# A change to a kernel

A Trainium2 kernel in Tile. Each change is traced through the code before it is run; then its result is given, and at the end why.

## The inputs

From the reference program:

~~~python
D_MODEL = 1024
BATCH = 1
SEQ = 512
DEPTH = 1
DEC_BATCH = 8
DEC_SEQ = 1
PAST_LEN = 4096
PAGE_SIZE = 128
N_RET_HEADS = 4
RET_DK = 256
RET_DV = 512
RET_QK = N_RET_HEADS * RET_DK
RET_V = N_RET_HEADS * RET_DV
CHUNK = 128
ROPE_BASE = 10000.0
CONV_CH = D_MODEL
CONV_WIDTH = 31
CONV_STATE = CONV_WIDTH - 1
D_FF = -(-(8 * D_MODEL) // (3 * 256)) * 256
EPS = 1e-6
SPLITS = [RET_QK, RET_QK, RET_V, RET_V, CONV_CH, CONV_CH, D_MODEL, D_MODEL]
D_IN = sum(SPLITS)
SPLIT_IDX = [int(v) for v in np.cumsum(SPLITS)[:-1]]
kernel_name = "retention_conformer_parallel_decoder_step"
_first_inputs = setup_inputs
_narrow_inputs = setup_inputs
~~~

The reference program's inputs, by name, type and shape:

~~~text
x_prompt: float32 [1, 512, 1024]
x_sample: float32 [8, 1, 1024]
c_prompt: float32 [1, 1024]
c_sample: float32 [8, 1024]
state_ret: float32 [1, 8, 4, 256, 512]
state_conv: float32 [1, 8, 30, 1024]
w_in: float32 [1, 1024, 10240]
w_ada: float32 [1, 1024, 6144]
b_ada: float32 [1, 6144]
g_pre1: float32 [1, 1024]
g_post1: float32 [1, 1024]
g_pre2: float32 [1, 1024]
g_post2: float32 [1, 1024]
conv_w: float32 [1, 31, 1024]
conv_b: float32 [1, 1024]
conv_ln_g: float32 [1, 1024]
conv_ln_b: float32 [1, 1024]
w_conv_out: float32 [1, 1024, 1024]
ret_gn_g: float32 [1, 2048]
w_ret_out: float32 [1, 2048, 1024]
w_out: float32 [1, 1024, 1024]
w_ffn_gate: float32 [1, 1024, 2816]
w_ffn_up: float32 [1, 1024, 2816]
w_ffn_down: float32 [1, 2816, 1024]
~~~

## The kernel

This version passes the check below. Parts that the changes do not touch are left out, as marked.

~~~python
from collections import deque
import numpy as np
import concourse.bass as bass
import concourse.tile as tile
from concourse import mybir
F32 = mybir.dt.float32
F32R = mybir.dt.float32r
I32 = mybir.dt.int32
AF = mybir.ActivationFunctionType
ALU = mybir.AluOpType
AX = mybir.AxisListType
PSUM = bass.MemoryType.PSUM
DRAM = bass.MemoryType.DRAM
P = 128
D = 1024
KT = 8
L = 512
NB = 8
T = L + NB
HT = T // 2
NH = 4
DK = 256
DV = 512
CW = 31
CS = CW - 1
DFF = 2816
NF = DFF // P
PAST = 4096
EPS = 1e-6
MAGIC = float(0x5F3759DF)
T4_BUFS = 44
T2_BUFS = 7
DMA_AHEAD = 2
SPLIT_AHEAD = 8000.0
V_PRE1, V_POST1, V_PRE2, V_POST2, V_CB, V_LNG, V_LNB = (8 * i for i in range(7))
V_GN = 56
V_BADA = 72
V_CW = 120
V_GDEC = 368
V_COLS = 384
C_ONE = 128
C_SEL = 256
C_COLS = 265
def log_gamma():
    f = np.float32
    return np.log(f(1.0) - np.exp(np.linspace(np.log(f(1.0 / 32.0)), np.log(f(1.0 / 512.0)), NH, dtype=f)))
LOG_GAMMA = log_gamma()
GAMMA = [float(np.exp(np.float32(v))) for v in LOG_GAMMA]
class Item:
    after = None
    def __init__(self, pe, post=None, pieces=(), cost=0.0, pre=None):
        self.pe, self.post, self.pieces, self.cost, self.pre = pe, post, list(pieces), cost, pre
class Piece:
    def __init__(self, k, src, shape, split=True):
        self.k, self.src, self.shape, self.want_split = k, src, list(shape), split
        self.raw = self.hi = self.lo = None
    def load(self):
        self.raw = self.k.t4(self.shape)
        self.k.nc.sync.dma_start(self.raw, self.src)
    def split(self):
        if self.want_split:
            self.hi, self.lo = self.k.split(self.raw, self.shape, late=self.k.late_w)
            self.raw = None
class Ctx:
    def __init__(self, tc, pools):
        self.tc, self.nc = tc, tc.nc
        self.big, self.mid, self.small, self.acc, self.ps, self.dram = pools
        self.n = 0
        self.dve_t = 0.0
        self.pe_t = 0.0
        self.hq, self.lq = deque(), deque()
        self.late, self.late_w = [], []
    def _t(self, pool, shape, dt, tag):
        self.n += 1
        return pool.tile(list(shape), dt, tag=tag, name=f"{tag}_{self.n}")
    def t4(self, shape, dt=F32):
        return self._t(self.big, shape, dt, "T4")
    def t2(self, shape, dt=F32):
        return self._t(self.mid, shape, dt, "T2")
    def sm(self, shape, tag, dt=F32):
        return self._t(self.small, shape, dt, tag)
    def pacc(self):
        return self._t(self.acc, [P, 2, 512], F32, "acc")
    def pps(self):
        return self._t(self.ps, [P, 512], F32, "ps")
    def _n(self, ap):
        n = 1
        for s in ap.shape[1:]:
            n *= s
        return n
    def dve(self, ap, rate=0.96, extra=0.0):
        self.dve_t += self._n(ap) / rate + 75 + extra
    def tt(self, out, a, b, op):
        self.dve(out)
        self.nc.vector.tensor_tensor(out=out, in0=a, in1=b, op=op)
    def add(self, out, a, b):
        self.tt(out, a, b, ALU.add)
    def sub(self, out, a, b):
        self.tt(out, a, b, ALU.subtract)
    def mul(self, out, a, b):
        self.tt(out, a, b, ALU.mult)
    def stt(self, out, a, s, b, op0, op1):
        self.dve(out, extra=40)
        self.nc.vector.scalar_tensor_tensor(out=out, in0=a, scalar=s, in1=b, op0=op0, op1=op1)
    def ts(self, out, a, s1, s2, op0, op1=None):
        self.dve(out, rate=1.92, extra=60)
        if op1 is None:
            self.nc.vector.tensor_scalar(out, a, s1, None, op0=op0)
        else:
            self.nc.vector.tensor_scalar(out, a, s1, s2, op0=op0, op1=op1)
    def act(self, out, a, func, bias=None, scale=None):
        kw = {}
        if bias is not None:
            kw["bias"] = bias
        if scale is not None:
            kw["scale"] = scale
        self.nc.scalar.activation(out, a, func, **kw)
    def copy(self, out, a):
        self.nc.scalar.copy(out, a)
    def split(self, raw, shape, tiles=None, late=None):
        if tiles is None:
            tiles = (self.t4(shape, F32R), self.t4(shape, F32R))
        hi, lo = tiles
        self.copy(hi, raw)
        if late is None:
            late = self.late
        late.append(lambda: self.sub(lo, raw, hi.bitcast(F32)))
        return hi, lo
    def settle(self, q):
        while q:
            q.pop(0)()
    def rsqrt(self, m, alloc):
        i1 = alloc(I32)
        self.ts(i1, m.bitcast(I32), 1, None, ALU.logical_shift_right)
        y = alloc(F32)
        self.ts(y.bitcast(I32), i1, -1.0, MAGIC, ALU.mult, ALU.add)
        a = alloc(F32)
        for _ in range(3):
            self.mul(a, y, y)
            self.stt(a, a, -0.5, m, ALU.mult, ALU.mult)
            self.stt(y, a, 1.5, y, ALU.add, ALU.mult)
        return y
    def rsqrt_small(self, ps_ap, n, c):
        m = self.sm([P, 8], "rs_m")[:n, :c]
        self.ts(m, ps_ap, 1.0 / D, EPS, ALU.mult, ALU.add)
        cnt = [0]
        def al(dt):
            cnt[0] += 1
            return self.sm([P, 8], f"rs_{cnt[0]}", dt)[:n, :c]
        return self.rsqrt(m, al)
    def mm(self, out, w, x, start, stop):
        self.nc.tensor.matmul(out, lhsT=w, rhs=x, start=start, stop=stop)
    def task(self, q, cost, fn, tag=None):
        q.append((cost, fn, tag))
    def flush(self, q, tag):
        while any(t[2] == tag for t in q):
            q.popleft()[1]()
    def background(self):
        while True:
            q = self.hq if self.hq else self.lq
            if not q or self.dve_t + (0 if q is self.hq else q[0][0]) > self.pe_t:
                return
            q.popleft()[1]()
            self.settle(self.late)
    def run(self, items, dma_ahead, split_ahead):
        pieces, first = [], {}
        for i, it in enumerate(items):
            for p in it.pieces:
                if p not in first:
                    first[p] = len(pieces)
                    pieces.append(p)
        loaded = done = 0
        tops = [max([first[p] for p in it.pieces], default=-1) + 1 for it in items]
        top = 0
        for i, it in enumerate(items):
            top = max(top, tops[i])
            want = max(top, max(tops[i:i + 2]))
            t, j = 0.0, i + 1
            while j < len(items) and t < split_ahead:
                if tops[j]:
                    want = max(want, min(tops[j], top + 3))
                t += items[j].cost
                j += 1
            while loaded < min(len(pieces), want + dma_ahead):
                pieces[loaded].load()
                loaded += 1
            fresh = done < tops[i]
            while done < min(len(pieces), want):
                pieces[done].split()
                done += 1
# ... lines 191 to 203 left out
            self.dve_t = max(self.dve_t, self.pe_t - 2000.0)
            if self.late and not self.late_w and self.lq:
                self.lq.popleft()[1]()
            self.settle(self.late_w)
            self.settle(self.late)
def layer_body(tc, ins, outs):
    nc = tc.nc
    with tc.tile_pool(name="big", bufs=T4_BUFS) as big, tc.tile_pool(name="mid", bufs=T2_BUFS) as mid, \
            tc.tile_pool(name="small", bufs=1) as small, \
            tc.tile_pool(name="acc", bufs=2, space=PSUM) as acc, \
            tc.tile_pool(name="ps", bufs=4, space=PSUM) as ps, \
            tc.tile_pool(name="dram", bufs=1, space=DRAM) as dram, tc.manual_schedule():
        emit(Ctx(tc, (big, mid, small, acc, ps, dram)), ins, outs)
def halves(ap2d):
    return ap2d.rearrange("p (a b) -> p a b", a=2)
def emit(k, ins, outs):
# ... lines 220 to 231 left out
    X = []
# ... lines 233 to 237 left out
    def ada_src(blk, i):
        return ins["w_ada"][blk, i]
    def ada_finish(blk, src, ncol):
        def pe():
            t = k.pps()
            pe.t = t
            for m in range(4):
                nc.tensor.transpose(t[:, m * 32:m * 32 + ncol], src()[:ncol, m * P:(m + 1) * P], ident[:ncol, :ncol])
        def post():
            o = blk * 4
            v = pe.t.rearrange("p (a b) -> p a b", b=32)[:, 0:4, :]
            bias = vec[:, V_BADA + o:V_BADA + o + 4].unsqueeze(2).to_broadcast([P, 4, 9])
            if ncol == 18:
                r = k.sm([P, 4, 9], "ada_r")
                add(r, v[:, :, 9:18], bias)
                v, bias = r, v
                add(mod[:, o:o + 4, :], v, bias[:, :, 0:9])
            else:
                add(mod[:, o:o + 4, :], v[:, :, 0:9], bias)
        return Item(pe, post, cost=450)
    def ada_item(blk, native=False):
        pcs = [Piece(k, ada_src(blk, i), [P, 2, 512], split=not native) for i in range(4)]
        box = {}
        def post():
            e = k.t2([P, 512])
            n = 9 if native else 18
            k.copy(e[:n, :], box["ps"][:n, :])
            box["e"] = e
        def step(i):
            def pe():
                if i == 0:
                    box["ps"] = k.pps()
                t = box["ps"]
                pc = pcs[i]
                for c in range(2):
                    kt = 2 * i + c
                    if native:
                        k.mm(t[:9, :], cs32[:, kt, :], pc.raw[:, c, :], kt == 0, kt == KT - 1)
                    else:
                        k.mm(t[:18, :], cs[:, kt, :], pc.hi[:, c, :], kt == 0, False)
                        k.mm(t[:18, :], cs[:, kt, :], pc.lo[:, c, :], False, kt == KT - 1)
            return Item(pe, post if i == 3 else None, [pcs[i]], 1720 if native else 870)
        return [step(i) for i in range(4)] + [ada_finish(blk, lambda: box["e"], 9 if native else 18)]
    def fold(t, n, out=None):
        o = out if out is not None else k.t2([P, n])
        add(o, t[:, 0, :], t[:, 1, :])
        return o
    def chunks(n):
        return (104, [104 * i for i in range(5)]) if n == T else (87, [0, 87, 173])
    def token_sums(srcs, n, dst):
        def pe():
            t = k.pps()
            box[dst] = t
            w, starts = chunks(n)
            ss = srcs()
            for c, o in enumerate(starts):
                for i, q in enumerate(ss):
                    k.mm(t[:w, c:c + 1], q[:, o:o + w], ones[:, 0:1], i == 0, i == len(ss) - 1)
        return pe
    def token_rsqrt(n, src, dst, q, tag):
        w, starts = chunks(n)
        def f():
            box[dst] = k.rsqrt_small(box[src][:w, :len(starts)], w, len(starts))
        k.task(q, 1200, f, tag=tag)
    def token_bcast(n, src, dst):
        w, starts = chunks(n)
        def pe():
            t = k.pps() if n == HT else k.pacc().rearrange("p a b -> p (a b)")
            box[dst] = t
            for c, o in enumerate(starts):
                k.mm(t[:, (o if n == HT else P * c):][:, :w], box[src][:, c:c + 1].to_broadcast([w, P]),
                     ident[:w, :w], True, True)
        return pe
    def wide(name):
        r = k.t2([P, T])
        k.copy(r.rearrange("p (c i) -> p c i", c=5), box[name][:, :5 * P].rearrange("p (c i) -> p c i", c=5)[:, :, :104])
        return r
# ... lines 315 to 328 left out
    def col_sum_pe(src, dst, scale_cost=0):
        def pe():
            t = k.pacc()
            box[dst] = t
            for a in range(2):
                k.mm(t[:, a, :HT], ones, box[src][:, a * HT:(a + 1) * HT], True, True)
        return pe
    def x_stats_post():
        token_rsqrt(T, "xs", "xr", k.hq, "xr")
    AM = k.sm([P, KT, 9], "AM")
    def scale_of(dst, gcol, mcol):
        g = vec[:, gcol:gcol + 8].unsqueeze(2).to_broadcast([P, KT, 9])
        k.stt(dst, mod[:, mcol:mcol + 8, :], 1.0, g, ALU.add, ALU.mult)
    H = []
    def scale_x(ps):
        r = box["r"]
        for p in ps:
            xs = X[p][:, :, L:T]
            mul(xs, xs, AM[:, 2 * p:2 * p + 2, 1:9])
            for s in range(2):
                k.stt(X[p][:, s, 0:L], X[p][:, s, 0:L], AM[:, 2 * p + s, 0:1], r[:, 0:L], ALU.mult, ALU.mult)
            mul(xs, xs, r[:, L:T].unsqueeze(1).to_broadcast([P, 2, NB]))
# ... lines 351 to 366 left out
    def xin(S, kt, a):
        hi, lo = S[kt // 2]
        c = slice(a * HT, (a + 1) * HT)
        return hi[:, kt % 2, c], lo[:, kt % 2, c]
# ... lines 371 to 385 left out
    def gemm(src, S, post, n=KT, sides=(0, 1), piece=None):
        pc = piece or Piece(k, src, [P, n, P])
        holder = {}
        pe = gemm_pe(lambda kt: (pc.hi[:, kt, :], pc.lo[:, kt, :]), n, S, holder, sides)
        it = Item(pe, lambda: post(holder["t"]), [pc], n * 3 * 111 * len(sides))
        it.parts = lambda c: [Item(gemm_pe(lambda kt: (pc.hi[:, kt, :], pc.lo[:, kt, :]), n, S, holder, sides, a, b),
                                   it.post if b == n else None, [pc], (b - a) * 3 * 111 * len(sides))
                              for a, b in ((0, c), (c, n))]
        return it
    def win(col):
        return ins["w_in"][col]
    def pv(t):
        return t[:, :, :HT]
    items = []
# ... lines 400 to 413 left out
        def go(i):
            def f():
                mul(h2[i], h2[i], w[:, 15 * i:15 * i + 15].unsqueeze(3).to_broadcast([P, 15, KT, NB]))
            return f
        def rd(i):
            def f():
                k.dve(h2[i])
                nc.vector.tensor_reduce(out=scv if i == 0 else red, in_=h2[i].rearrange("p t k b -> p k b t"),
                                        op=ALU.add, axis=AX.X)
                if i == 1:
                    add(scv, scv, red)
                    add(scv, scv, vec[:, V_CB:V_CB + 8].unsqueeze(2).to_broadcast([P, KT, NB]))
            return f
# ... lines 427 to 431 left out
        def wcol(s, sh):
            c = V_CW + (2 * p + s) * CW + CS - sh
            return vec[:, c:c + 1]
        def first():
            conv[p] = k.t4([P, 2, T])
            c, g = conv[p], glu[p]
            for s in range(2):
                j = 2 * p + s
                k.ts(c[:, s, 0:L], g[:, s, 0:L], wcol(s, 0), vec[:, V_CB + j:V_CB + j + 1], ALU.mult, ALU.add)
                k.stt(c[:, s, L:T], g[:, s, L:T], wcol(s, 0), scv[:, j, :], ALU.mult, ALU.add)
        def tap(sh):
            def f():
                c, g = conv[p], glu[p]
                for s in range(2):
                    k.stt(c[:, s, sh:L], g[:, s, 0:L - sh], wcol(s, sh), c[:, s, sh:L], ALU.mult, ALU.add)
                if sh == CW - 1:
                    del glu[p]
            return f
# ... lines 450 to 452 left out
        def total():
            if p == 0:
                box["lt"] = k.t2([P, T])
                add(box["lt"], conv[0][:, 0, :], conv[0][:, 1, :])
                return
            for s in range(2):
                add(box["lt"], box["lt"], conv[p][:, s, :])
            if p == 3:
                box["lns"] = box["lt"]
# ... lines 462 to 464 left out
        def post_a(t, j=j):
            g = k.t2([P, T])
            k.act(halves(g), pv(t), AF.Sigmoid)
            box["sig"] = g
# ... lines 469 to 503 left out
            def post0(t, nm=nm):
                raw = k.t4([P, 2, T])
                tb = k.t2([P, T])
                mul(halves(raw[:, 0, :]), pv(t), cos)
                mul(halves(tb), pv(t), sin)
                d[nm + "raw"], d[nm + "tb"] = raw, tb
# ... lines 510 to 528 left out
        def pe():
            t, u = k.pps(), k.pps()
            d["rows_ps"], d["qk_ps"] = t, u
            for i, nm in enumerate(("qraw", "kraw")):
                for dt in range(2):
                    nc.tensor.transpose(t[:NB, i * DK + dt * P:i * DK + (dt + 1) * P], d[nm][:, dt, L:T], ident)
            k.mm(u[:, 0:NB], ones, d["qkp"], True, True)
        def post():
            r = k.t2([P, 512])
            k.copy(r[:NB, :], d["rows_ps"][:NB, :])
            nc.gpsimd.dma_start(qk_rows[h], r[:NB, :].rearrange("b (i d) -> b i d", i=2))
            q16 = k.sm([P, NB], "qk16")
            k.ts(q16, d["qk_ps"][:, 0:NB], 1.0 / 16.0, None, ALU.mult)
            d["qk16"] = q16
        return Item(pe, post, cost=900)
    def bcast_rows(h, i, g):
        t = k.t4([P, 4, DK])
        nc.gpsimd.dma_start(t, qk_rows[h][4 * g:4 * g + 4, i, :].unsqueeze(0).to_broadcast([P, 4, DK]))
        return t
# ... lines 548 to 550 left out
        def load(b):
            if b % 4 == 0:
                d["qb", b // 4] = bcast_rows(h, 0, b // 4)
            s0[b] = k.t4([P, 4, DK])
            nc.gpsimd.dma_start(s0[b], ins["sret"][h, b])
        def go(b):
            def f():
                if b + 2 < NB:
                    load(b + 2)
                for vt in range(4):
                    junk = k.t2([P, DK])
                    k.dve_t += 345
                    nc.vector.tensor_tensor_reduce(out=junk, in0=s0[b][:, vt, :], in1=d["qb", b // 4][:, b % 4, :],
                                                   op0=ALU.mult, op1=ALU.add, scale=1.0, scalar=0.0,
                                                   accum_out=d["y0"][:, vt, b:b + 1])
                del s0[b]
            return f
        def total():
            t = k.sm([P, 4, NB], "sg_t")
            mul(t, vsm[:, h], d["qk16"].unsqueeze(1).to_broadcast([P, 4, NB]))
            y = k.sm([P, 4, NB], "sg_y")
            k.stt(y, d["y0"], GAMMA[h] / 16.0, t, ALU.mult, ALU.add)
            d["sy"] = y
        def start():
            d["y0"] = k.sm([P, 4, NB], "y0")
            load(0)
            load(1)
        def queue():
            for b in range(NB):
                k.task(k.hq, 1400, go(b))
            k.task(k.hq, 300, total, tag=f"y0_{h}")
        return Item(start), Item(queue)
    def vb(ap):
        return ap.rearrange("p v b -> p b v")
    def sample_gn1(h):
        d = hd[h]
        def pe():
            u = k.pps()
            d["sps"] = u
            k.mm(u[:, 0:4 * NB], ones, d["sy"].rearrange("p v b -> p (v b)"), True, True)
        def post():
            red = k.sm([P, NB], "sg_r")
            k.dve_t += 120
            nc.vector.tensor_reduce(out=red, in_=vb(d["sps"][:, 0:4 * NB].rearrange("p (v b) -> p v b", v=4)),
                                    op=ALU.add, axis=AX.X)
            k.stt(d["sy"], red.unsqueeze(1).to_broadcast([P, 4, NB]), -1.0 / DV, d["sy"], ALU.mult, ALU.add)
            sq = k.sm([P, 4, NB], "sg_t")
            mul(sq, d["sy"], d["sy"])
            d["ssq"] = sq
# ... lines 600 to 602 left out
        def pe():
            u = k.pps()
            d["sps"] = u
            k.mm(u[:, 0:4 * NB], ones, d["ssq"].rearrange("p v b -> p (v b)"), True, True)
# ... lines 607 to 613 left out
            def al(dt):
                cnt[0] += 1
                return k.sm([P, NB], f"sg_n{cnt[0]}", dt)
# ... lines 617 to 625 left out
            def post(t, vt=vt):
                if vt % 2 == 0:
                    d["v"][vt // 2] = k.t4([P, 2, T])
                v = d["v"][vt // 2]
                k.copy(halves(v[:, vt % 2, :]), pv(t))
                k.copy(vsm[:, h, vt, :], v[:, vt % 2, L:T])
# ... lines 632 to 635 left out
        def pe():
            d["kt_ps"] = [k.pps(), k.pps()]
            for jt in range(4):
                t = d["kt_ps"][jt // 2]
                for dt in range(2):
                    c = (jt % 2) * DK + dt * P
                    nc.tensor.transpose(t[:, c:c + P], d["kraw"][:, dt, jt * P:(jt + 1) * P], ident)
        def post():
            hi, lo = k.t4([P, 4, DK], F32R), k.t4([P, 4, DK], F32R)
            for jt in range(4):
                src = d["kt_ps"][jt // 2][:, (jt % 2) * DK:(jt % 2 + 1) * DK]
                g = vec[:, V_GDEC + 4 * h + jt:V_GDEC + 4 * h + jt + 1]
                k.act(hi[:, jt, :], src, AF.Copy, scale=g)
                k.late.append(lambda jt=jt, src=src, g=g: k.stt(lo[:, jt, :], src, g, hi[:, jt, :].bitcast(F32),
                                                                ALU.mult, ALU.subtract))
            d["kd"] = (hi, lo)
# ... lines 652 to 656 left out
        def pre():
            d["D"] = k.t2([P, L])
            nc.gpsimd.dma_start(d["D"], ins["decay"][h])
# ... lines 660 to 662 left out
            def pe(jt=jt, i0=i0):
                t = k.pps()
                d["s_ps"] = t
                kh, kl = d["k"]
                qh, ql = d["q"]
                n = L - i0
                j = slice(jt * P, (jt + 1) * P)
                for dt in range(2):
                    k.mm(t[:, :n], kh[:, dt, j], qh[:, dt, i0:L], dt == 0, False)
                    k.mm(t[:, :n], kh[:, dt, j], ql[:, dt, i0:L], False, False)
                    k.mm(t[:, :n], kl[:, dt, j], qh[:, dt, i0:L], False, dt == 1)
            def post(jt=jt, o=o):
                n = L - jt * P
                if jt % 2 == 0:
                    d["P"][jt // 2] = (k.t4([P, 2, L], F32R), k.t4([P, 2, L], F32R))
                hi, lo = d["P"][jt // 2]
                r = k.t2([P, L])
                mul(r[:, :n], d["s_ps"][:, o:o + n], d["D"][:, :n])
                c = slice(jt * P, L)
                k.split(r[:, :n], None, (hi[:, jt % 2, c], lo[:, jt % 2, c]))
# ... lines 683 to 689 left out
            def pe(jt=jt):
                t = k.pps()
                d["v_ps"] = t
                for vt in range(4):
                    nc.tensor.transpose(t[:, vt * P:(vt + 1) * P], d["v"][vt // 2][:, vt % 2, jt * P:(jt + 1) * P],
                                        ident)
            def post(jt=jt):
                if jt % 2 == 0:
                    d["V"][jt // 2] = (k.t4([P, 2, DV], F32R), k.t4([P, 2, DV], F32R))
                hi, lo = d["V"][jt // 2]
                k.split(d["v_ps"], None, (hi[:, jt % 2, :], lo[:, jt % 2, :]))
            res.append(Item(pe, post, cost=440))
        return res
    def head_g(h):
        d = hd[h]
        d["g"] = {}
        res = []
        for vt in range(4):
            def post(t, vt=vt):
                if vt % 2 == 0:
                    d["g"][vt // 2] = k.t4([P, 2, T])
                k.act(halves(d["g"][vt // 2][:, vt % 2, :]), pv(t), AF.Silu)
            res.append(gemm(win(32 + 4 * h + vt), H, post))
        return res
    def head_y(h):
        d = hd[h]
        d["y"] = {}
        d["y_ps"] = {}
        res = []
        mv = k.sm([P, 4, 2], "gn_mv")
        for it in range(4):
            def pe(it=it):
                t = k.pps()
                d["y_ps"][it] = t
                c = slice(it * P, (it + 1) * P)
                for jt in range(it + 1):
                    ph, pl = d["P"][jt // 2]
                    vh, vl = d["V"][jt // 2]
                    s = jt % 2
                    k.mm(t, ph[:, s, c], vh[:, s, :], jt == 0, False)
                    k.mm(t, ph[:, s, c], vl[:, s, :], False, False)
                    k.mm(t, pl[:, s, c], vh[:, s, :], False, jt == it)
            def post(it=it):
                st = k.sm([P, 6], "gn_st")
                k.dve_t += 700
                nc.vector.bn_stats(st, d["y_ps"][it])
                nc.vector.bn_aggr(mv[:, it, :], st)
                if it < 3:
                    return
                m = k.sm([P, 4], "gn_m")
                k.ts(m, mv[:, :, 1], EPS, None, ALU.add)
                cnt = [0]
                def al(dt):
                    cnt[0] += 1
                    return k.sm([P, 4], f"gn_n{cnt[0]}", dt)
                r = k.rsqrt(m, al)
                nb = k.sm([P, 4], "gn_b")
                k.stt(nb, mv[:, :, 0], -1.0, r, ALU.mult, ALU.mult)
                for i in range(4):
                    if i % 2 == 0:
                        d["y"][i // 2] = k.t4([P, 2, DV])
                    k.act(d["y"][i // 2][:, i % 2, :], d["y_ps"][i], AF.Identity, bias=nb[:, i:i + 1],
                          scale=r[:, i:i + 1])
            res.append(Item(pe, post, cost=3 * (it + 1) * 216))
        return res
    def head_state(h):
        d = hd[h]
        def pe():
            t = k.pacc()
            d["st_ps"] = t
            kh, kl = d["kd"]
            for dt in range(2):
                c = slice(dt * P, (dt + 1) * P)
                for jt in range(4):
                    vh, vl = d["V"][jt // 2]
                    s = jt % 2
                    k.mm(t[:, dt, :], kh[:, jt, c], vh[:, s, :], jt == 0, False)
                    k.mm(t[:, dt, :], kh[:, jt, c], vl[:, s, :], False, False)
                    k.mm(t[:, dt, :], kl[:, jt, c], vh[:, s, :], False, jt == 3)
        def post():
            s = k.t4([P, 2, DV])
            k.copy(s, d["st_ps"])
            nc.gpsimd.dma_start(outs["ret_p"][h].rearrange("t p v -> p t v"), s)
        return Item(pe, post, cost=5200)
    def head_yt(h):
        d = hd[h]
        d["gated"] = []
        res = []
        for vt in range(4):
            def pe(vt=vt):
                t = k.pps()
                d["yt_ps"] = t
                for it in range(4):
                    nc.tensor.transpose(t[:, it * P:(it + 1) * P], d["y"][it // 2][:, it % 2, vt * P:(vt + 1) * P],
                                        ident)
            def post(vt=vt):
                g = d["g"][vt // 2]
                s = vt % 2
                gn = vec[:, V_GN + 4 * h + vt:V_GN + 4 * h + vt + 1]
                k.stt(g[:, s, 0:L], d["yt_ps"], gn, g[:, s, 0:L], ALU.mult, ALU.mult)
                mul(g[:, s, L:T], g[:, s, L:T], d["sy"][:, vt, :])
                if s == 1:
                    d["gated"].append(k.split(g, [P, 2, T]))
            res.append(Item(pe, post, cost=440))
        return res
    def head_out(h):
        d = hd[h]
        res = []
        for i in range(4):
            pc = Piece(k, ins["w_ret_out"][h, i], [P, 2, 4, P])
            for s in range(2):
                m = 2 * i + s
                holder = {}
                def pe(pc=pc, s=s, holder=holder):
                    gemm_pe(lambda kt: (pc.hi[:, s, kt, :], pc.lo[:, s, kt, :]), 4, d["gated"], holder)()
                def post(m=m, holder=holder):
                    if h == 0:
                        if m % 2 == 0:
                            retacc[m // 2] = k.t4([P, 2, T])
                        k.copy(halves(retacc[m // 2][:, m % 2, :]), pv(holder["t"]))
                    else:
                        r = halves(retacc[m // 2][:, m % 2, :])
                        add(r, pv(holder["t"]), r)
                res.append(Item(pe, post, [pc], 4 * 6 * 111))
        return res
    def ln_mean():
        def post():
            m = k.t2([P, T])
            k.ts(halves(m), pv(box["lm"]), 1.0 / D, None, ALU.mult)
            sq = {}
            def f(p):
                sub(conv[p], conv[p], m.unsqueeze(1).to_broadcast([P, 2, T]))
                sq[p] = k.t4([P, 2, T])
                k.act(sq[p], conv[p], AF.Square)
            def g(p):
                add(sq[0], sq[0], sq.pop(p))
            def fin():
                box["lnv"] = fold(sq[0], T)
            for fn, p in ((f, 0), (f, 1), (f, 2), (g, 1), (f, 3), (g, 2), (g, 3)):
                k.task(k.lq, 1150, lambda fn=fn, p=p: fn(p))
            k.task(k.lq, 620, fin, tag="lnv")
        return Item(col_sum_pe("lns", "lm"), post, cost=870, pre=lambda: k.flush(k.lq, "conv"))
    CO = []
    def ln_var():
        def post():
            b = {}
            b["r"] = wide("lb")
            def f(ps):
                for p in ps:
                    mul(conv[p], conv[p], b["r"].unsqueeze(1).to_broadcast([P, 2, T]))
                for p in ps:
                    for s in range(2):
                        kt = 2 * p + s
                        c = conv[p][:, s, :]
                        k.act(c, c, AF.Silu, bias=vec[:, V_LNB + kt:V_LNB + kt + 1],
                              scale=vec[:, V_LNG + kt:V_LNG + kt + 1])
            later = []
            def g(p):
                CO.append(k.split(conv.pop(p), [P, 2, T], late=later))
            def last(p):
                later.pop(0)()
            k.task(k.lq, 2300, lambda: f((0, 1)))
            k.task(k.lq, 0, lambda: g(0))
            k.task(k.lq, 0, lambda: g(1))
            k.task(k.lq, 1150, lambda: last(0))
            k.task(k.lq, 1150, lambda: last(1))
            k.task(k.lq, 2300, lambda: f((2, 3)))
            k.task(k.lq, 0, lambda: g(2))
            k.task(k.lq, 0, lambda: g(3))
            k.task(k.lq, 1150, lambda: last(2))
            k.task(k.lq, 1150, lambda: last(3), tag="co")
        return [Item(token_sums(lambda: [box["lnv"]], T, "lv"), lambda: token_rsqrt(T, "lv", "lr", k.hq, "lr"),
                     cost=1100, pre=lambda: k.flush(k.lq, "lnv")),
                Item(token_bcast(T, "lr", "lb"), post, cost=1100, pre=lambda: k.flush(k.hq, "lr"))]
    def interleave(*seqs):
        out = []
        for grp in zip(*seqs):
            for g in grp:
                out += g if isinstance(g, list) else [g]
        return out
    for h in range(NH):
        kq, vs, gs = head_kq(h), head_v(h), head_g(h)
        y0a, y0b = sample_y0(h)
        if h == 0:
            items += kq + vs[:1] + [head_rows(h), y0a] + vs[1:3] + [y0b] + vs[3:]
        else:
            yt, ro = head_yt(h - 1), head_out(h - 1)
            items += [kq[0], sample_gn1(h - 1), kq[1], kq[2], sample_gn2(h - 1), kq[3], yt[0], yt[1], vs[0], yt[2],
                      yt[3]]
            items += [vs[1], head_rows(h), y0a, vs[2]] + ro[:4] + [vs[3], y0b] + ro[4:]
        sc, vt = head_scores(h), head_vt(h)
        items += [head_kt(h), sc[0], sc[1], gs[0], sc[2], sc[3], gs[1], vt[0], vt[1], gs[2], vt[2], vt[3], gs[3]]
        if h == 3:
            items.append(ln_mean())
        items += head_y(h)
        items.append(head_state(h))
    def state_unit(h, b):
        box2 = {}
        def go():
            s0, kb = box2["s0"], box["kb", h, b // 4]
            kv = k.t4([P, 4, DK])
            for vt in range(4):
                k.act(kv[:, vt, :], kb[:, b % 4, :], AF.Copy, scale=vsm[:, h, vt, b:b + 1])
            def fin():
                k.stt(s0, s0, GAMMA[h], kv, ALU.mult, ALU.add)
                nc.gpsimd.dma_start(outs["ret_s"][h, b], s0)
            k.late.append(fin)
        def load():
            if b % 4 == 0:
                box["kb", h, b // 4] = bcast_rows(h, 1, b // 4)
            box2["s0"] = k.t4([P, 4, DK])
            nc.gpsimd.dma_start(box2["s0"], ins["sret"][h, b])
        return load, go
    us = [state_unit(h, b) for h in range(NH) for b in range(NB)]
    ns = [0]
    def with_states(seq, limit, step=1):
        out = []
        start = ns[0]
        def state_item(i):
            def pe():
                if i == start:
                    us[i][0]()
                    if i + 1 < limit:
                        us[i + 1][0]()
                if i + 2 < limit:
                    us[i + 2][0]()
                us[i][1]()
            return Item(pe)
        for n, it in enumerate(seq):
            out.append(it)
            if n % step == 0 and ns[0] < limit:
                out.append(state_item(ns[0]))
                ns[0] += 1
        return out
    sgr = {}
    def gr_item(j):
        def post(t):
            if j % 2 == 0:
                sgr[j // 2] = k.t4([P, 2, T])
            k.act(halves(sgr[j // 2][:, j % 2, :]), pv(t), AF.Sigmoid)
        return gemm(win(64 + j), H, post)
    gr = [gr_item(j) for j in range(KT)]
    yt, ro = head_yt(3), head_out(3)
    lv = ln_var()
    seq = [gr[0], sample_gn1(3), gr[1], gr[2], lv[0], sample_gn2(3), gr[3], lv[1], yt[0], yt[1], gr[4], yt[2], yt[3],
           gr[5], gr[6]] + ro + gr[7:]
    MG = []
    sgc = {}
    gcs, cos_ = [], []
    for j in range(KT):
        def post_c(t, j=j):
            if j % 2 == 0:
                sgc[j // 2] = k.t4([P, 2, T])
            k.act(halves(sgc[j // 2][:, j % 2, :]), pv(t), AF.Sigmoid)
        def post_o(t, j=j):
            p, s = j // 2, j % 2
            mc = k.t2([P, T])
            mul(halves(mc), pv(t), halves(sgc[p][:, s, :]))
            r = retacc[p][:, s, :]
            mul(r, r, sgr[p][:, s, :])
            add(r, r, mc)
            if s == 1:
                MG.append(k.split(retacc[p], [P, 2, T]))
                del retacc[p], sgr[p], sgc[p]
        gcs.append(gemm(win(72 + j), H, post_c))
        it = gemm(ins["w_conv_out"][j], CO, post_o)
        if j == 0:
            it.pre = lambda: k.flush(k.lq, "co")
        cos_.append(it)
    fill = deque(ada2[4][:4])
    for b in range(5, 10):
        fill.extend(ada2[b][:1] + ada2[b - 1][4:] + ada2[b][1:4])
    fill.append(ada2[9][4])
    def filled(seq, n):
        out = []
        for it in seq:
            out.append(it)
            if it.pieces:
                for _ in range(n):
                    if fill:
                        out.append(fill.popleft())
        return out
    merge = gcs[:4]
    for j in range(4):
        merge += [cos_[j], gcs[4 + j]]
    merge += cos_[4:]
    items += filled(seq, 1)
    items += with_states(filled(merge, 1), 8, 3)
    items += fill
    fill.clear()
    MX = {}
    XR = []
    run2 = {}
    GT = k.sm([P, KT, 9], "GT")
    AM2 = k.sm([P, KT, 9], "AM2")
    def side(ap, a):
        return ap[..., a * HT:(a + 1) * HT]
    def sq_pair(key, src, a, p, s=None, later=None):
        if s in (None, 0):
            run2[key, a, p] = k.t2([P, 2, HT])
        q = run2[key, a, p]
        k.act(q if s is None else q[:, s, :], src, AF.Square)
        if s in (None, 1) and 0 < p < 3:
            def f():
                add(run2[key, a, 0], run2[key, a, 0], run2.pop((key, a, p)))
            (later or k.late.append)(f)
    def proj_post(store, key, m, sides, gain):
        def post(t):
            if m % 2 == 0 and m // 2 not in store:
                store[m // 2] = k.t4([P, 2, T])
            dst = store[m // 2][:, m % 2, :]
            for a in sides:
                n = HT if a == 0 else L - HT
                o, q = side(dst, a), t[:, a, :HT]
                k.act(o[:, :n], q[:, :n], AF.Copy, scale=gain[:, m, 0:1])
                if a == 1:
                    k.copy(o[:, n:], q[:, n:])
                sq_pair(key, q, a, m // 2, m % 2,
                        later=lambda f: k.task(k.hq, 700, f, tag=f"{key}_{a}_{m}"))
        return post
    def sample_gain(store, gain, p):
        t = store[p][:, :, L:T]
        mul(t, t, gain[:, 2 * p:2 * p + 2, 1:9])
    def load_x():
        for p in range(4):
            x = k.t4([P, 2, T])
            nc.gpsimd.dma_start(x, ins["xT"][:, 2 * p:2 * p + 2, :])
            XR.append(x)
    def sum_pe(key, a):
        return token_sums(lambda: [q[:, s, :] for p in (0, 3) for q in (run2.pop((key, a, p)),) for s in range(2)],
                          HT, f"{key}_{a}")
    def root_items(key, a, post, pre):
        nm = f"{key}_{a}"
        return [Item(sum_pe(key, a), lambda: token_rsqrt(HT, nm, "r" + nm, k.hq, "r" + nm), cost=2500,
                     pre=lambda: k.flush(k.hq, pre)),
                Item(token_bcast(HT, "r" + nm, "b" + nm), post, cost=650, pre=lambda: k.flush(k.hq, "r" + nm))]
    H2 = []
    def post1(a):
        def post():
            b = {}
            def muls(p):
                def f():
                    if a == 1:
                        sample_gain(MX, GT, p)
                    t = side(MX[p], a)
                    mul(t, t, b["r"].unsqueeze(1).to_broadcast([P, 2, HT]))
                return f
            def adds(p, later):
                def f():
                    x = side(XR[p], a)
                    add(x, x, side(MX[p], a))
                    sq_pair("x1", x, a, p, later=later.append)
                return f
            b["r"] = box[f"bmix_{a}"][:, :HT]
            later = []
            k.task(k.hq, 700, muls(0))
            for p in range(4):
                if p < 3:
                    k.task(k.hq, 700, muls(p + 1))
                k.task(k.hq, 700, adds(p, later))
            k.task(k.hq, 1400, lambda: k.settle(later), tag=f"post1_{a}")
        return post
    def pre2(a):
        def post():
            b = {}
            n = HT if a == 0 else L - HT
            def muls(p):
                def f():
                    u = side(MX[p], a)
                    mul(u, side(XR[p], a), b["r"].unsqueeze(1).to_broadcast([P, 2, HT]))
                return f
            def parts(p):
                def f():
                    u = side(MX[p], a)
                    if a == 0:
                        H2.append((k.t4([P, 2, T], F32R), k.t4([P, 2, T], F32R)))
                    hi, lo = (side(q, a) for q in H2[p])
                    for s in range(2):
                        kt = 2 * p + s
                        k.act(hi[:, s, :n], u[:, s, :n], AF.Identity, bias=mod[:, 24 + kt, 0:1],
                              scale=AM2[:, kt, 0:1])
                    w = k.t2([P, 2, HT])
                    if a == 1:
                        mul(w[:, :, n:], u[:, :, n:], AM2[:, 2 * p:2 * p + 2, 1:9])
                    for s in range(2):
                        kt = 2 * p + s
                        k.ts(w[:, s, :n], u[:, s, :n], AM2[:, kt, 0:1], mod[:, 24 + kt, 0:1], ALU.mult, ALU.add)
                    if a == 1:
                        add(w[:, :, n:], w[:, :, n:], mod[:, 24 + 2 * p:26 + 2 * p, 1:9])
                        k.copy(hi[:, :, n:], w[:, :, n:])
                    b[p] = lambda: sub(lo, w, hi.bitcast(F32))
                return f
            b["r"] = box[f"bx1_{a}"][:, :HT]
            k.task(k.hq, 700, muls(0))
            for p in range(4):
                if p < 3:
                    k.task(k.hq, 700, muls(p + 1))
                k.task(k.hq, 700, parts(p))
                if p:
                    k.task(k.hq, 700, lambda p=p: b[p - 1]())
            k.task(k.hq, 700, lambda: b[3](), tag=f"pre2_{a}")
        return post
    def gains():
        mul(GT, mod[:, 16:24, :], vec[:, V_POST1:V_POST1 + 8].unsqueeze(2).to_broadcast([P, KT, 9]))
        scale_of(AM2, V_PRE2, 32)
    load_it = Item(load_x, gains)
    wpc = [Piece(k, ins["w_out"][j], [P, KT, P]) for j in range(KT)]
    def wout(j, sides):
        return gemm(None, MG, proj_post(MX, "mix", j, sides, GT), sides=sides, piece=wpc[j])
    def hflush(tag):
        return lambda: k.flush(k.hq, tag)
    items.append(load_it)
    for j in range(KT):
        items.append(wout(j, (0,)))
    wb = [wout(j, (1,)) for j in range(KT)]
    sa, sx = root_items("mix", 0, post1(0), "mix_0_5"), root_items("x1", 0, pre2(0), "post1_0")
    sb = root_items("mix", 1, post1(1), "mix_1_5")
    items += wb[:1] + sa[:1] + wb[1:2] + sa[1:] + wb[2:5] + sx[:1] + wb[5:6] + sx[1:] + wb[6:] + sb[:1]
    tail_sb = sb[1:]
    ACT = {}
    NLAG = 4
    def ffn(f, sides, pcs):
        def post_g(t):
            g = k.t2([P, T])
            if len(sides) == 2:
                k.act(halves(g), pv(t), AF.Silu)
            else:
                k.act(side(g, sides[0]), t[:, sides[0], :HT], AF.Silu)
            box["sg"] = g
        def post_u(t):
            p, s = f // 2, f % 2
            if p not in ACT:
                ACT[p] = (k.t4([P, 2, T], F32R), k.t4([P, 2, T], F32R))
            hi, lo = ACT[p]
            g = box["sg"]
            if len(sides) == 2:
                mul(halves(g), pv(t), halves(g))
                k.split(g, None, (hi[:, s, :], lo[:, s, :]))
            else:
                a = sides[0]
                mul(side(g, a), t[:, a, :HT], side(g, a))
                k.split(side(g, a), None, (side(hi[:, s, :], a), side(lo[:, s, :], a)))
        return [gemm(None, H2, post_g, sides=sides, piece=pcs[0]),
                gemm(None, H2, post_u, sides=sides, piece=pcs[1])]
    fpc = [(Piece(k, ins["w_gate"][f], [P, KT, P]), Piece(k, ins["w_up"][f], [P, KT, P])) for f in range(NF)]
    for f in range(NLAG):
        its = ffn(f, (0,), fpc[f])
        if f == 0:
            its[0].pre = hflush("pre2_0")
            sy = root_items("x1", 1, pre2(1), "post1_1")
            its = its[:1] + tail_sb + its[1:]
        items += its
        if f == 2:
            items[-1:-1] = sy[:1]
            items += sy[1:]
    for f in range(NLAG):
        its = ffn(f, (1,), fpc[f])
        if f == 0:
            its[0].pre = hflush("pre2_1")
        items += its
    fill.extend(ada2[10][:4] + ada2[11][:1] + ada2[10][4:] + ada2[11][1:])
    items += with_states(filled([it for f in range(NLAG, NF) for it in ffn(f, (0, 1), fpc[f])], 1), len(us))
    Y = {}
    def down(m, sides, pcs):
        holder = {}
        post = proj_post(Y, "y", m, sides, GT2)
        res = []
        for c, pc in enumerate(pcs):
            def pe(c=c, pc=pc):
                if c == 0:
                    holder["t"] = k.pacc()
                t = holder["t"]
                for i in range(pc.shape[1]):
                    kt = 8 * c + i
                    for a in sides:
                        xh, xl = xin(ACT, kt, a)
                        k.mm(t[:, a, :HT], pc.hi[:, i, :], xh, kt == 0, False)
                        k.mm(t[:, a, :HT], pc.hi[:, i, :], xl, False, False)
                    for a in sides:
                        k.mm(t[:, a, :HT], pc.lo[:, i, :], xin(ACT, kt, a)[0], False, kt == NF - 1)
            res.append(Item(pe, (lambda: post(holder["t"])) if c == len(pcs) - 1 else None, [pc],
                            pc.shape[1] * 3 * 111 * len(sides)))
        return res
    def down_pieces(m):
        return [Piece(k, ins["w_down"][m][:, 8 * i:min(NF, 8 * i + 8), :], [P, min(8, NF - 8 * i), P])
                for i in range(3)]
    GT2 = k.sm([P, KT, 9], "GT2")
    def gains2():
        mul(GT2, mod[:, 40:48, :], vec[:, V_POST2:V_POST2 + 8].unsqueeze(2).to_broadcast([P, KT, 9]))
    def final(a):
        def post():
            r = box[f"by_{a}"][:, :HT]
            if a == 1:
                for p in range(4):
                    sample_gain(Y, GT2, p)
            def last(p):
                t, x = side(Y[p], a), side(XR[p], a)
                add(x, x, t)
                nc.sync.dma_start(outs["yT"][:, 2 * p:2 * p + 2, a * HT:(a + 1) * HT], x)
            for p in range(4):
                t = side(Y[p], a)
                mul(t, t, r.unsqueeze(1).to_broadcast([P, 2, HT]))
                if p:
                    last(p - 1)
            last(3)
        return post
    dp = [down_pieces(m) for m in range(KT)]
    items.append(Item(gains2))
    for m in range(KT - 2):
        items += down(m, (0, 1), dp[m])
    for m in range(KT - 2, KT):
        items += down(m, (0,), dp[m])
    da = root_items("y", 0, final(0), "y_0_5")
    db = root_items("y", 1, final(1), "y_1_5")
    b6, b7 = (down(m, (1,), dp[m]) for m in range(KT - 2, KT))
    items += b6[:1] + da[:1] + b6[1:2] + da[1:] + b6[2:] + b7 + db
    k.run(items, DMA_AHEAD, SPLIT_AHEAD)
    while k.lq:
        k.lq.popleft()[1]()
_IN_ORDER = ["xT", "cT", "vec", "cst", "w_ada", "w_in", "rope", "decay", "sconv", "sret", "w_ret_out", "w_conv_out",
             "w_out", "w_gate", "w_up", "w_down"]
_OUT_SHAPES = {
    "yT": (P, KT, T),
    "ret_p": (NH, 2, P, DV),
    "ret_s": (NH, NB, P, 4, DK),
    "conv_p": (P, KT, CS),
    "conv_s": (P, CS, KT, NB),
}
def _layouts(i):
    f = np.float32
    a = {n: np.asarray(v) for n, v in i.items()}
    xcat = np.concatenate([a["x_prompt"].reshape(L, D), a["x_sample"].reshape(NB, D)], 0)
    ccat = np.concatenate([a["c_prompt"].reshape(1, D), a["c_sample"].reshape(NB, D)], 0)
    def fm(m):
        return m.reshape(-1, KT, P).transpose(2, 1, 0)
    def tiles(w):
        n, m = w.shape
        return w.reshape(n // P, P, m // P, P).transpose(2, 1, 0, 3)
    def col(v):
        return v.reshape(-1, P).T
    lg = LOG_GAMMA.astype(f)
    n = np.arange(P, dtype=f)
    gdec = np.stack([np.exp(lg[h] * (f(L - 1) - (jt * P + n))) for h in range(NH) for jt in range(4)], 1).astype(f)
    cw = a["conv_w"][0].T.reshape(KT, P, CW).transpose(1, 0, 2).reshape(P, KT * CW)
    vec = np.concatenate([col(a[nm][0]) for nm in ("g_pre1", "g_post1", "g_pre2", "g_post2", "conv_b", "conv_ln_g",
                                                   "conv_ln_b", "ret_gn_g", "b_ada")] + [cw, gdec], 1)
    cst = np.zeros((P, C_COLS), f)
    cst[:, 0:P] = np.eye(P)
    cst[:, C_ONE:C_ONE + P] = 1.0
    for r in range(18):
        cst[r, C_SEL + r % 9] = 1.0
    inv = (10000.0 ** (-np.arange(0, DK, 2) / DK)).astype(f)
    pos = np.concatenate([np.arange(L), np.full(NB, PAST)]).astype(f)
    ang = inv[:, None] * pos[None, :]
    rope = np.stack([np.cos(ang), np.sin(ang)], 1).astype(f)
    df = np.arange(L)[None, :] - np.arange(P)[:, None]
    decay = np.stack([np.where(df >= 0, np.exp(lg[h] * np.maximum(df, 0).astype(f)), 0.0) / 16.0
                      for h in range(NH)]).astype(f)
    out = {
        "xT": fm(xcat), "cT": fm(ccat), "vec": vec, "cst": cst,
        "w_ada": a["w_ada"][0].reshape(4, 2, P, 12, 512).transpose(3, 0, 2, 1, 4),
        "w_in": tiles(a["w_in"][0]),
        "rope": rope, "decay": decay,
        "sconv": a["state_conv"][0].reshape(NB, CS, KT, P).transpose(3, 1, 2, 0),
        "sret": a["state_ret"][0].reshape(NB, NH, DK, 4, P).transpose(1, 0, 4, 3, 2),
        "w_ret_out": a["w_ret_out"][0].reshape(NH, 4, P, 4, 2, P).transpose(0, 3, 2, 4, 1, 5),
        "w_conv_out": tiles(a["w_conv_out"][0]),
        "w_out": tiles(a["w_out"][0]),
        "w_gate": tiles(a["w_ffn_gate"][0]),
        "w_up": tiles(a["w_ffn_up"][0]),
        "w_down": tiles(a["w_ffn_down"][0]),
    }
    return {nm: np.ascontiguousarray(out[nm]) for nm in _IN_ORDER}
def _returns(r):
    y = r["yT"].transpose(2, 1, 0).reshape(T, D)
    return (
        np.ascontiguousarray(y[:L]).reshape(1, L, D),
        np.ascontiguousarray(y[L:]).reshape(NB, 1, D),
        r["ret_p"].reshape(1, 1, NH, DK, DV),
        np.ascontiguousarray(r["ret_s"].transpose(1, 0, 4, 3, 2)).reshape(1, NB, NH, DK, DV),
        np.ascontiguousarray(r["conv_p"].transpose(2, 1, 0)).reshape(1, 1, CS, D),
        np.ascontiguousarray(r["conv_s"].transpose(3, 1, 2, 0)).reshape(1, NB, CS, D),
    )
def kernel(**inputs):
    import concourse.bacc as _bacc
    import concourse.tile as _tile
    from concourse.bass_utils import run_bass_kernel_spmd as _run
    nc = _bacc.Bacc("TRN2", target_bir_lowering=False, num_devices=1)
    arrays = _layouts(inputs)
    ins = {n: nc.dram_tensor(n, v.shape, mybir.dt.from_np(v.dtype), kind="ExternalInput").ap()
           for n, v in arrays.items()}
    outs = {n: nc.dram_tensor(n, s, F32, kind="ExternalOutput").ap() for n, s in _OUT_SHAPES.items()}
    with _tile.TileContext(nc) as tc:
        layer_body(tc, ins, outs)
    r = _run(nc, [arrays], core_ids=[0])
    return _returns(r.results[0])
~~~

## The check

Each version is built for the chip and then run in the instruction-level simulator with its race detector on. The run must end, and the outputs must be finite and agree with the reference within bounds. A version can fail by a data race, a semaphore race, a deadlock, NaN or inf, wrong values, a read of memory that it has not written, or a refusal by the build. The simulator fills memory that was never written with NaN and refuses most reads of bytes that still belong to an earlier tile. Tile gives a tile its slot at its first write; tiles of one tag take their slots in the order in which the code first writes them, while other ready work may be reordered; a deadlock over slots is found when the kernel is built.

## Change 1, to the kernel above

~~~diff
--- before.py
+++ after.py
@@ -1107,7 +1107,7 @@
     items += wb[:1] + sa[:1] + wb[1:2] + sa[1:] + wb[2:5] + sx[:1] + wb[5:6] + sx[1:] + wb[6:] + sb[:1]
     tail_sb = sb[1:]
     ACT = {}
-    NLAG = 4
+    NLAG = 5
     def ffn(f, sides, pcs):
         def post_g(t):
             g = k.t2([P, T])
@@ -1148,7 +1148,7 @@
             its[0].pre = hflush("pre2_1")
         items += its
     fill.extend(ada2[10][:4] + ada2[11][:1] + ada2[10][4:] + ada2[11][1:])
-    items += with_states(filled([it for f in range(NLAG, NF) for it in ffn(f, (0, 1), fpc[f])], 1), len(us))
+    items += with_states(filled([it for f in range(NLAG, NF) for it in ffn(f, (0, 1), fpc[f])], 1), len(us), 2)
     Y = {}
     def down(m, sides, pcs):
         holder = {}
~~~

### Trace

1. The diff, in order.
 - `NLAG = 4` becomes 5. This touches the two one-sided FFN loops, the order of `fpc` pieces, `ACT` tiles (tag T4, 44 slots) and the start of the two-sided loop.
 - The last `with_states` call gains `step=2`. This touches how often `state_item` is inserted, hence T4 tiles `s0`, `kb`, `kv` and the DMA to `outs["ret_s"]`.

2. Does an odd NLAG break `ACT`? Side 0 at f=4 gives p=2, s=0, and `if p not in ACT` makes `ACT[2]`. Side 1 at f=4 reuses it. The two-sided f=5 has p=2, s=1 and finds the key, so it writes the other half. At f=0..4 both sides are written, and f=5..21 covers the rest. `down` reads kt 0..21, all written. Closed.

3. Do the held pieces overflow T4 in the one-sided part? At the side-0 `post_u` of f=4, live tiles are:
 - ten pieces as hi/lo, 20;
 - two raws from `DMA_AHEAD`, 2;
 - `H2` 8, `XR` 4, `ACT` 6;
 - `MX`, at most 4.

 The total is at most 44 of 44. At f=3's gate item, one piece splits: 18 + 3 raws + 2 + `H2` 8 + `XR` 4 + `MX` 4 + `ACT` 4 = 43. In the side-1 pass `hflush("pre2_1")` ends `MX`, and pieces fall away two by two. The printed lines fit, with no spare; part of `run` is left out.

4. How many states must the last call emit? `us` has 4 × 8 = 32 entries. The first call has limit 8, step 3. `fill` begins as 4 + 5·5 + 1 = 30 items; `seq` holds 8 `gr` and 8 `ro` items with pieces and takes 16, leaving 14. `merge` has 4 + 8 + 4 = 16 gemms, so the filled list is 30 long. Hits are n = 0, 3, ..., 21, eight states, and `ns[0]` is 8. The last call owes states 8..31, which is 24.

5. How many does it emit? The gemms are f=5..21, 17 × 2 = 34. `fill.extend(ada2[10][:4] + ada2[11][:1] + ada2[10][4:] + ada2[11][1:])` holds ten items, as each `ada_item` returns four steps and a finish. `filled(..., 1)` inserts all ten, so the list is 44 long. `if n % step == 0 and ns[0] < limit` fires at n = 0, 2, ..., 42, which is 22 times. First trip: state 8 at n=0. Middle: state 18 at n=20. Last: state 29 at n=42. `ns[0]` ends at 30. The old form had 46 items at step 1, ample for 24.

6. Does anything else emit states 30 and 31? State 28's `us[i + 2][0]()` loads 30 and state 29 loads 31, but only `us[i][1]()` queues `fin`, and that runs for i itself. No later printed call uses `us`. Thus `nc.gpsimd.dma_start(outs["ret_s"][h, b], s0)` never runs for h=3, b=6 and b=7. Those two blocks, [128, 4, 256] floats each, have no other printed writer.

7. Does spreading states to the end overflow T4 first? At f=21's gate item, live are `H2` 8, `XR` 4, `ACT` 22, s0 of state 29 and one `kb`: 36. The s0 of 30 has no reader after its DMA and frees. Pieces: gate 2, up 2, three raw `w_down` pieces, and the first split's hi: 8, total 44. The `lo` is first written by the late `sub`; if that settles after the gate's matmuls, the gate's two tiles are free. At state 29: 34 + up 2 + first down piece 2 + two raws + s0, `kb`, `kv` 3 + the load for 31 = 44. It fits at the limit, though the exact settling line in `run` is left out. No cycle is proved.

8. Are the dangling loads a race? Each s0 of 30 and 31 is a DMA write to a tile that Tile tracks; a later tenant of the slot waits for the release. Closed.

9. What does the missing write look like? Memory never written holds NaN in the simulator, and `_returns` passes `ret_s` out whole, so [3,6] and [3,7] come back NaN. This is certain on every schedule. A slot deadlock is possible because the margin is nil, but the count does not reach it. The forecast is non-finite values in the sample retention state.

Verdict before the run: it produces NaN or inf (chance of passing: 3 in 100).

### Result

The version produced NaN or inf.

~~~text
output 0 (1, 512, 1024): relative error 1.861e-06 (under 2e-2 is asked for); farthest at (0, 275, 246): 10.207344055175781 for 10.207414627075195
output 1 (8, 1, 1024): relative error 2.210e-06 (under 2e-2 is asked for); farthest at (6, 0, 877): 7.454513072967529 for 7.4544358253479
output 2 (1, 1, 4, 256, 512): relative error 7.025e-07 (under 2e-2 is asked for); farthest at (0, 0, 3, 255, 182): -101.24889373779297 for -101.25080871582031
output 3 (1, 8, 4, 256, 512): relative error nan (under 2e-2 is asked for); farthest at (0, 6, 3, 0, 0): nan for 34.90257263183594; 262144 of 4194304 elements are not finite
output 4 (1, 1, 30, 1024): relative error 6.372e-07 (under 2e-2 is asked for); farthest at (0, 0, 22, 624): 6.048184871673584 for 6.048215866088867
output 5 (1, 8, 30, 1024): relative error 4.713e-07 (under 2e-2 is asked for); farthest at (0, 7, 29, 682): -6.269571304321289 for -6.269587993621826
~~~

## Trying a fix

Steps 5 and 6 found it: the message's 262144 non-finite elements are two `[256, 512]` blocks, the first at sample 6, head 3, hence states 30 and 31. The new step 2 set it off; a repair must supply two more hits among the 44 items.

~~~diff
--- before.py
+++ after.py
@@ -1149,5 +1149,7 @@
         items += its
     fill.extend(ada2[10][:4] + ada2[11][:1] + ada2[10][4:] + ada2[11][1:])
-    items += with_states(filled([it for f in range(NLAG, NF) for it in ffn(f, (0, 1), fpc[f])], 1), len(us), 2)
+    ffn_seq = filled([it for f in range(NLAG, NF) for it in ffn(f, (0, 1), fpc[f])], 1)
+    items += with_states(ffn_seq[:4], 12)
+    items += with_states(ffn_seq[4:], len(us), 2)
     Y = {}
     def down(m, sides, pcs):
~~~

Four items at step 1 emit states 8 to 11; the remaining 40 at step 2 emit 12 to 31, so all 32 blocks are written. The exact count leaves no spare. State 12 loads three `s0` tiles at once, but `ACT` is still small there. Near the end, states 30 and 31 prefetch nothing, so T4 pressure should not exceed that of the run that ended. The left-out lines of `run` keep a slot deadlock possible, though unlikely. Chance of passing: 93 in 100.

The patched version passed the check.

The run confirms that all 32 states are stored and that T4 still fits; the patched version was not run on a chip. The patch cures the fault and keeps `NLAG = 5` and step 2 on 40 items. It gives up step 2 on the first four, and the split moves the loads of states 12 and 13 from the items of states 10 and 11 to that of state 12. `with_states` still does not test that `ns[0]` reaches `limit`. The two missing hits need not have come from the 44 items: the first call's 30 items at step 3 hold ten hits, so a limit of 10 there would by count serve too (not run).

## Why change 1 failed

An output block holds a result only if its store is emitted. The check fills memory never written with NaN, and Tile orders only what the code emits. Before the change, step 1 over 46 items left 22 places to spare; at step 2 even `NLAG = 4` would give 23. A chip would be harmed too: by the code, nothing writes those blocks, so they would hold whatever was there before (not run).

The trace in hindsight. Step 5 decided it, with step 4's count of states owed and step 6's proof that a load does not store. Recounted from the printed lines, all three hold.

The slot totals in steps 3 and 7 add up to 44 as written, but rest partly on the left-out lines of `run`. The failing run ended with every output compared, so for that version the open doubt about a slot deadlock is settled, and no race was reported for the dangling loads that step 8 had closed. The patched version places the states differently and passed too. No second fault showed.

To carry over. When a change thins or shortens a loop that also hands out a fixed number of work items, count the firings against the items owed, and check that each output block's store is emitted, not only its prefetch.
